# A change to a kernel

A Trainium2 kernel in Tile for eight cores. Each change is traced through the code before it is run; then its result is given, and at the end why.

## The inputs

From the reference program:

~~~python
D_MODEL = 1024
BATCH = 1
SEQ = 256
DEPTH = 2
DEC_BATCH = 1
DEC_SEQ = 2048
PAST_LEN = 512
GRID_W = 64
N_MIXERS = 2
N_CONV_LAYERS = (DEPTH + 1) // 2
N_NA_LAYERS = DEPTH // 2
CONV_WIDTH = D_MODEL
CONV_K = 31
N_HEADS = 16
HEAD_DIM = D_MODEL // N_HEADS
NA_WIDTH = N_HEADS * HEAD_DIM
NA_ROW_WIN = 8
NA_COL_WIN = 16
Q_BLOCK = 128
EPS = 1e-6
NEG_INF = -1e30
kernel_name = 'hybrid_conv_natten_prefix_dit_step'
_drawn_inputs = setup_float32
def setup_float32(seed: int = 0) -> dict:
    key = jax.random.key(0)
    ks = jax.random.split(key, 20)
    f32 = jnp.float32
    nrm = lambda k, shape, s: jax.random.normal(k, shape, f32) * s
    return {
        'x_prompt': nrm(ks[0], (BATCH, SEQ, D_MODEL), 1.0),
        'x_sample': nrm(ks[1], (DEC_BATCH, DEC_SEQ, D_MODEL), 1.0),
        'c': nrm(ks[2], (DEC_BATCH, D_MODEL), 1.0),
        'cache_k': nrm(ks[3], (DEC_BATCH, N_NA_LAYERS, PAST_LEN, N_HEADS, HEAD_DIM), 1.0),
        'cache_v': nrm(ks[4], (DEC_BATCH, N_NA_LAYERS, PAST_LEN, N_HEADS, HEAD_DIM), 1.0),
        'c_ctx': nrm(ks[5], (D_MODEL,), 1.0),
        'norm_g': 1.0 + nrm(ks[6], (DEPTH, D_MODEL), 0.02),
        'ada_w': nrm(ks[7], (DEPTH, D_MODEL, 3 * D_MODEL), 0.5 * D_MODEL ** -0.5),
        'ada_b': nrm(ks[8], (DEPTH, 3 * D_MODEL), 0.02),
        'conv_w_in': nrm(ks[9], (N_CONV_LAYERS, D_MODEL, 3 * CONV_WIDTH), D_MODEL ** -0.5),
        'conv_dw_w': nrm(ks[10], (N_CONV_LAYERS, CONV_K, CONV_WIDTH), CONV_K ** -0.5),
        'conv_dw_b': nrm(ks[11], (N_CONV_LAYERS, CONV_WIDTH), 0.02),
        'conv_ln_g': 1.0 + nrm(ks[12], (N_CONV_LAYERS, CONV_WIDTH), 0.02),
        'conv_ln_b': nrm(ks[13], (N_CONV_LAYERS, CONV_WIDTH), 0.02),
        'conv_w_out': nrm(ks[14], (N_CONV_LAYERS, CONV_WIDTH, D_MODEL), CONV_WIDTH ** -0.5),
        'na_w_in': nrm(ks[15], (N_NA_LAYERS, D_MODEL, 4 * NA_WIDTH), D_MODEL ** -0.5),
        'na_rpb': nrm(ks[16], (N_NA_LAYERS, N_HEADS, 2 * NA_ROW_WIN - 1, 2 * NA_COL_WIN - 1), 0.1),
        'na_w_out': nrm(ks[17], (N_NA_LAYERS, NA_WIDTH, D_MODEL), NA_WIDTH ** -0.5),
        'final_g': 1.0 + nrm(ks[18], (D_MODEL,), 0.02),
    }
def setup_float32(seed=0):
    import zlib
    import numpy as np
    out = dict(_drawn_inputs(seed))
    spreads = {}
    factors = {'cache_k': 5.229,
     'cache_v': 4.376,
     'norm_g': 2.965,
     'conv_dw_b': 8.0,
     'conv_ln_g': 8.0,
     'conv_ln_b': 8.0,
     'na_rpb': 64.0,
     'final_g': 8.202}
    for name, (base, spread) in spreads.items():
        noise = np.random.default_rng([zlib.crc32(name.encode()), seed]).standard_normal(out[name].shape)
        drawn = base * np.exp(spread * noise) if base else spread * noise
        out[name] = __import__('jax').numpy.asarray(drawn.astype(out[name].dtype))
    for name, factor in factors.items():
        out[name] = (out[name] * factor).astype(out[name].dtype)
    return out
def setup_inputs():
    return {k: jnp.asarray(v).astype(jnp.bfloat16) for k, v in setup_float32(0).items()}
~~~

## The kernel

This version passes the check below. Parts that the changes do not touch are left out, as marked.

~~~python
import ml_dtypes
import numpy as np
import concourse.bass as bass
from concourse import mybir
BF = mybir.dt.bfloat16
F32 = mybir.dt.float32
AF = mybir.ActivationFunctionType
OP = mybir.AluOpType
AX = mybir.AxisListType
CORES = ("core_a", "core_b", "hbm")
GROUPS = [list(range(8))]
EPS = 1e-6
XW = 352
CW = 320
TW = 288
ND = [12] * 7 + [6]
RT = [(0, 11), (4, 15), (12, 15), (20, 12)]
RTYPE = [0, 1, 1, 2]
TY_ROW = [(4, 11), (0, 15), (0, 12)]
COL0 = [0, 8, 24, 32]
TY_COL = [16, 8, 0]
CTYPE = [0, 1, 1, 2]
TYOFF = {}
# ... lines 24 to 26 left out
        TYOFF[(_a, _b)] = _o
# ... lines 28 to 37 left out
def _mask_table():
# ... lines 39 to 41 left out
    for a in range(3):
        rt = reps_r[a]
        k0 = RT[rt][0]
        for b in range(3):
            nr = RT[rt][1]
            j = reps_c[b]
            nr = (nr + 3) // 4 * 4
# ... lines 49 to 61 left out
def kernel(tc, ins, outs):
    nc = tc.nc
    V, S, T, G, SY = nc.vector, nc.scalar, nc.tensor, nc.gpsimd, nc.sync
# ... lines 65 to 73 left out
    st_all = ExitStack()
    with st_all:
        P = st_all.enter_context(tc.tile_pool(name="persist", bufs=1))
        pss = ExitStack()
        PSX = [pss.enter_context(tc.tile_pool(name="ps", bufs=8, space=bass.MemoryType.PSUM, reuse_waits="tile"))]
        def ps(shape, dt=F32, name="ps"):
            return PSX[0].tile(shape, dt, name=name, tag="ps")
        x1T = P.tile([128, 8, TW], F32, name="x1T")
        AD = [P.tile([128, 2, 24], F32, name=f"AD{l}") for l in range(2)]
        GS = [P.tile([128, 2, 8], F32, name=f"GS{l}") for l in range(2)]
        vecs = P.tile([128, 48], F32, name="vecs")
        wnq = P.tile([128, 8, 4, 128], BF, name="wnq")
        h1 = [P.tile([128, 8, w], BF, name=f"h1{i}") for i, w in enumerate((128, 160))]
        OWN = [(0, 128), (128, 288)]
        ident = P.tile([128, 128], BF, name="ident")
        identf = P.tile([48, 48], F32, name="identf")
        ones = P.tile([128, 128], BF, name="ones")
        kcl = P.tile([128, 4, 128], BF, name="kcl")
        vc = P.tile([128, 4, 2, 65], BF, name="vc")
        edget = P.tile([128, 2], F32, name="edget")
        epst = P.tile([128, 1], F32, name="epst")
        warm2 = P.tile([128, 1], F32, name="warm2")
        l0s = ExitStack()
        L0 = l0s.enter_context(tc.tile_pool(name="l0", bufs=1))
        es = ExitStack()
        E = es.enter_context(tc.tile_pool(name="early", bufs=1))
        PE, DVE, ACT, SP = (mybir.EngineType.PE, mybir.EngineType.DVE, mybir.EngineType.Activation, mybir.EngineType.SP)
# ... lines 101 to 119 left out
        xT = L0.tile([128, 8, XW], BF, name="xT")
# ... lines 121 to 123 left out
        def load_adaw(l):
            adaw.append(E.tile([128, 8, 384], BF, name="adaw", tag="adaw", bufs=1))
# ... lines 126 to 131 left out
        def ada_send(l, pa):
            arow = E.tile([2, 384], F32, name="arow", tag="arow", bufs=1)
            agat.append(E.tile([2, 8, 384], F32, name="agat", tag="agat", bufs=1))
            V.tensor_tensor(out=arow[:], in0=pa[:], in1=adab[:, l, :], op=OP.add)
            with tc.collective(replica_groups=GROUPS, shared_outs=[agat[l][:]], sems=1) as cc:
                inc = cc.remote_dma_broadcast_einops(agat[l][:], arow[:], remote_sem=cc.sems[0], repeat="R p f -> S p R f")
                cc.wait_inc(cc.sems[0], inc, acquire=[agat[l][:]])
# ... lines 139 to 164 left out
        with tc.manual_schedule(engines={PE, DVE, ACT, SP}):
# ... lines 166 to 211 left out
            wz = L0.tile([128, 8, 1024], BF, name="wz", tag="w", bufs=3)
# ... lines 213 to 236 left out
            h0 = xh
            for k in range(8):
                for s, (a, b) in enumerate([(0, 288), (288, 352)]):
                    if k in (2, 5, 7):
                        S.activation(out=h0[:, k, a:b], in_=xh[:, k, a:b], func=AF.Identity, scale=GS[0][:, s, k:k + 1],
                                     bias=AD[0][:, s, k:k + 1])
# ... lines 243 to 251 left out
            S.copy(xT[:, :, 272:352], px[2][:, :, 16:96])
            diag_v(1, 0, 10)
            diag_s(1, 10, 19)
        u = L0.tile([128, 8, XW], BF, name="u")
        v = L0.tile([128, 8, CW], BF, name="v")
        zs = L0.tile([128, 8, CW], BF, name="zs")
        vq = L0.tile([128, 8, CW], BF, name="vq")
        pcs, accs = {}, {}
        def ab(m):
            pa_ = ps([128, XW], name="pa_")
            pb_ = ps([128, XW], name="pb_")
            for k in range(8):
                T.matmul(pb_[:], lhsT=wb[:, k, m * 128:(m + 1) * 128], rhs=h0[:, k, :], start=(k == 0), stop=(k == 7))
            for k in range(8):
                T.matmul(pa_[:], lhsT=wa[:, k, m * 128:(m + 1) * 128], rhs=h0[:, k, :], start=(k == 0), stop=(k == 7))
            sg = L0.tile([128, XW], F32, name="sg", tag="sg", bufs=2)
            S.activation(out=sg[:], in_=pb_[:], func=AF.Tanh, scale=0.5)
            V.scalar_tensor_tensor(out=u[:, m, :], in0=sg[:], scalar=1.0, in1=pa_[:], op0=OP.add, op1=OP.mult)
        def conv(m):
            pc = ps([128, CW], name="pc")
            pcs[m] = pc
            for i, t in enumerate(range(ND[m], 31)):
                T.matmul(pc[:], lhsT=dg[m][:, i, :], rhs=u[:, m, 1 + t:1 + t + CW], start=(t == ND[m]), stop=(t == 30))
        def tap(m, t):
            if t == 0:
                accs[m] = L0.tile([128, CW], F32, name="acc", tag="acc", bufs=3)
                V.tensor_scalar(out=accs[m][:], in0=u[:, m, 1:1 + CW], scalar1=wdw[:, m:m + 1], scalar2=vecs[:, 16 + m:17 + m],
                                op0=OP.mult, op1=OP.add)
            else:
                V.scalar_tensor_tensor(out=accs[m][:], in0=u[:, m, 1 + t:1 + t + CW], scalar=wdw[:, t * 8 + m:t * 8 + m + 1],
                                       in1=accs[m][:], op0=OP.mult, op1=OP.add)
        def taps(m):
            for i in range(6):
                if m > 0:
                    tap(m - 1, 6 + i)
                if m < 8:
                    tap(m, i)
        def vfin(m):
            V.tensor_tensor(out=v[:, m, :], in0=pcs[m][:], in1=accs[m][:], op=OP.add)
            S.activation(out=vq[:, m, :], in_=v[:, m, :], func=AF.Square)
# ... lines 292 to 345 stand in the diff
                                                     remote_sem=cc.sems[0], repeat="R p f -> S p R f")
                cc.wait_inc(cc.sems[0], inc, acquire=[H[i][:]])
        with tc.manual_schedule(engines={PE, DVE, ACT}):
            pmu = ps([128, CW], name="pmu")
            pms = ps([128, CW], name="pms")
            for m in range(8):
                ab(m)
                if m >= 1:
                    conv(m - 1)
                if m >= 2:
                    stats(m - 2)
# ... lines 357 to 359 left out
                if m < 6:
                    diag_s(m + 2, 6 if m == 0 else 0, 31 - ND[m + 2])
                if m >= 1:
                    vfin(m - 1)
                if m == 1:
                    ada_send(1, ada_rows(1))
                    ada_recv(1)
                if m == 3:
                    ada_params(1)
                    es.close()
# ... lines 370 to 375 stand in the diff
            for g in range(4):
# ... lines 377 to 410 stand in the diff
        l1s = ExitStack()
        r2s = ExitStack()
        R2 = r2s.enter_context(tc.tile_pool(name="r2", bufs=1, side="right", reuse_waits="tile"))
# ... lines 414 to 439 stand in the diff
        KcP = L1.tile([128, 512], BF, name="KcP")
        Kca = [L1.tile([128, 512], BF, name=f"Kca{h}") for h in range(2)]
        for h in range(2):
            G.memset(Kca[h][64:128, :], 0.0)
            G.memset(Kca[h][64:65, :], 1.0)
        QT = [L1.tile([128, 4, 4, 128], BF, name=f"QT{h}") for h in range(2)]
        for h in range(2):
            G.memset(QT[h][64 - h * 64:128 - h * 64, :, :, :], 0.0)
        Qa = [L1.tile([128, 2048], BF, name=f"Qa{h}") for h in range(2)]
        KT = L1.tile([128, 2048], BF, name="KT")
        Kb = [L1.tile([128, 4, 32, 32], BF, name=f"Kb{h}") for h in range(2)]
        ZT = L1.tile([128, 2048], BF, name="ZT")
        ZP = L1.tile([128, 256], BF, name="ZP")
        QP = L1.tile([128, 256], BF, name="QP")
        KP = L1.tile([128, 256], BF, name="KP")
        VP = L1.tile([128, 2, 2, 65], BF, name="VP")
        kv = L1.tile([128, 2, 2, 128], BF, name="kv")
        Vn = R2.tile([128, 16, 2, 65], BF, name="Vn")
        Vb = L1.tile([128, 4, 8, 2, 65], BF, name="Vb")
        G.memset(Vn[:, :, :, 64:65], 1.0)
        G.memset(VP[:, :, :, 64:65], 1.0)
        for h in range(2):
            G.memset(Qa[h][64:128, :], 0.0)
            G.memset(Kb[h][64:128, :, :, :], 0.0)
            G.memset(Kb[h][64:65, :, :, :], 1.0)
        HP = R2.tile([128, 8, 8, 32], BF, name="HP")
        HPf = HP[:].rearrange("p k r t -> p k (r t)")
# ... lines 467 to 473 stand in the diff
        def kproj(a, i):
            p = proj(1, lambda k: H[a][:, 4 * i:4 * i + 4, k, 0:128], 512)
            S.copy(halfview(KT[:, :], a)[:, 4 * i:4 * i + 4, :], p[:].rearrange("p (r c) -> p r c", c=128))
            for h in range(2):
                for j in range(4):
                    src = KT[h * 64:(h + 1) * 64, :].rearrange("p (r a w c) -> p r a w c", a=2, w=2, c=64)
                    dst = Kb[h][0:64, j, :, :].rearrange("p (r a w) c -> p r a w c", a=2, w=2)
                    V.tensor_copy(out=dst[:, 4 * i:4 * i + 4, a, :, :], in_=src[:, 4 * i:4 * i + 4, a, :, COL0[j]:COL0[j] + 32])
        def qproj(a, i):
            p = proj(0, lambda k: H[a][:, 4 * i:4 * i + 4, k, 0:128], 512)
            for h in range(2):
                S.mul(halfview(Qa[h][0:64, :], a)[:, 4 * i:4 * i + 4, :],
                      p[h * 64:(h + 1) * 64, :].rearrange("p (r c) -> p r c", c=128), 0.125)
            for r in range(4):
                rr = 4 * i + r
                pin = p[:, r * 128:(r + 1) * 128].rearrange("p (w j c) -> p j w c", w=2, j=4)
                q0 = (rr % 2) * 64 + a * 32
                for h in range(2):
                    hp = slice(h * 64, h * 64 + 64)
                    V.tensor_scalar_mul(QT[h][hp, :, rr // 2, q0:q0 + 32].rearrange("p j (w c) -> p j w c", w=2), pin[hp], 0.125)
        def zproj1(a, i):
# ... lines 495 to 501 stand in the diff
        def vblocks(a):
            for j in range(4):
# ... lines 504 to 565 stand in the diff
            u, h = i // 2, i % 2
            j, rt = u // 4, u % 4
            k0, nr = RT[rt]
            return u, h, j, rt, k0, nr, TYOFF[(RTYPE[rt], CTYPE[j])], (nr + 3) // 4
        def a_score(i, which):
            u, h, j, rt, k0, nr, o, nch = geo(i)
            t = PS.tile([128, 512], F32, name="s" + which, tag="s", bufs=3)
            if which == "c":
                T.matmul(t[:], lhsT=QT[h][:, j, rt, :], rhs=KcP[:], start=True, stop=True)
            else:
                T.matmul(t[:, 0:nr * 32], lhsT=QT[h][:, j, rt, :],
                         rhs=KT[:, :].rearrange("p (r c) -> p r c", c=64)[:, k0:k0 + nr, COL0[j]:COL0[j] + 32],
                         start=True, stop=True)
            st[("s" + which, i)] = t
        def a_max1(i):
            m2 = A.tile([128, 1], F32, name="m2", bufs=4)
            V.tensor_reduce(out=m2[:], in_=st.pop(("sc", i))[:], axis=AX.X, op=OP.max, negate=True)
            st[("m2", i)] = m2
        def a_max2(i):
            u, h, j, rt, k0, nr, o, nch = geo(i)
            W = nr * 32
            mm = A.tile([128, 1], BF, name="mm", bufs=4)
            tt = A.tile([128, 480], BF, name="tt", bufs=2)
            V.tensor_tensor_reduce(out=tt[:, 0:W], in0=st.pop(("sl", i))[:, 0:W], in1=biasT[:, h, o:o + W], scale=-1.0,
                                   scalar=st.pop(("m2", i))[:], op0=OP.add, op1=OP.min, accum_out=mm[:])
            st[("mm", i)] = mm
        def qrow(i):
            u, h, j, rt, k0, nr, o, nch = geo(i)
            return Qa[h][:, rt * 512:(rt + 1) * 512].rearrange("p (r c) -> p r c", c=64)[:, :, j * 16:(j + 1) * 16]
        def a_mrow(i):
            pn = PS.tile([128, 128], F32, name="pn", tag="m", bufs=1)
            T.matmul(pn[0:1, :], lhsT=st.pop(("mm", i))[:], rhs=ident[:], start=True, stop=True)
            S.copy(qrow(i)[64:65, :, :], pn[0:1, :].rearrange("p (r c) -> p r c", c=16))
        def a_exp(i):
            u, h, j, rt, k0, nr, o, nch = geo(i)
            lc = PS.tile([128, 4, 128], F32, name="lc", tag="d", bufs=2)
            for c_ in range(nch):
                T.matmul(lc[:, c_, :], lhsT=biasT[:, h, o + c_ * 128:o + c_ * 128 + 128], rhs=ident[:], start=True, stop=False)
                T.matmul(lc[:, c_, :], lhsT=Kb[h][:, j, k0 + 4 * c_:k0 + 4 * c_ + 4, :].rearrange("p r c -> p (r c)"), rhs=qrow(i),
                         start=False, stop=True)
            pl_ = A.tile([128, 4, 128], BF, name="pl_", bufs=3)
            S.activation(out=pl_[:, 0:nch, :], in_=lc[:, 0:nch, :], func=AF.Exp)
            cc_ = PS.tile([128, 4, 128], F32, name="cc", tag="d", bufs=2)
            for c_ in range(4):
                T.matmul(cc_[:, c_, :], lhsT=Kca[h][:, c_ * 128:(c_ + 1) * 128], rhs=qrow(i), start=True, stop=True)
            pcx = A.tile([128, 4, 128], BF, name="pcx", bufs=3)
            S.activation(out=pcx[:], in_=cc_[:], func=AF.Exp)
            st[("p", i)] = (pl_, pcx)
        def a_av(i):
            u, h, j, rt, k0, nr, o, nch = geo(i)
            if h == 0:
                st[("po", u)] = PS.tile([128, 2, 65], F32, name="po2", tag="o", bufs=2)
            po2 = st[("po", u)]
            pl_, pcx = st.pop(("p", i))
            for c_ in range(nch):
                T.matmul(po2[:, h, :], lhsT=pl_[:, c_, :], rhs=Vb[:, j, k0 // 4 + c_, h, :], start=(c_ == 0), stop=False)
            for c_ in range(4):
                T.matmul(po2[:, h, :], lhsT=pcx[:, c_, :], rhs=vc[:, c_, h, :], start=False, stop=(c_ == 3))
        def a_norm1(po2):
            rc = A.tile([128, 2], F32, name="rc", bufs=4)
            V.reciprocal(out=rc[:], in_=po2[:, :, 64])
            return rc
        def a_norm2(po2, rc):
            at = A.tile([128, 128], BF, name="at", bufs=3)
            V.tensor_tensor(out=at[:].rearrange("p (h d) -> p h d", h=2), in0=po2[:, :, 0:64],
                            in1=rc[:].unsqueeze(2).to_broadcast([128, 2, 64]), op=OP.mult)
            return at
        def a_pt(u):
            pt = PS.tile([128, 128], BF, name="pt", tag="m", bufs=1)
            T.transpose(pt[:], st.pop(("at", u))[:], ident[:])
            st[("pt", u)] = pt
        def a_gate(u, half):
            j, rt = u // 4, u % 4
            pt = st[("pt", u)]
            r = 2 * rt + half
            z = ZT[:, r * 256:(r + 1) * 256].rearrange("p (r c) -> p r c", c=64)[:, :, j * 16:(j + 1) * 16]
            jj = j % 2
            V.tensor_tensor(out=GT[j // 2][:, r, 0:128].rearrange("p (r c) -> p r c", c=32)[:, :, jj * 16:(jj + 1) * 16],
# ... lines 644 to 662 stand in the diff
            po2 = PS.tile([128, 2, 65], F32, name="po2", tag="o", bufs=2)
            d["t"] = []
            for h in range(2):
                ptp = PS.tile([128, 2, 128], BF, name="ptp", tag="d", bufs=2)
                for c_ in range(2):
                    T.transpose(ptp[:, c_, :], d["p"][h][:, c_ * 128:(c_ + 1) * 128], ident[:])
                pts = A.tile([128, 2, 128], BF, name="pts", bufs=2)
                S.copy(pts[:], ptp[:])
                d["t"].append(pts)
            for h in range(2):
                for c_ in range(2):
                    T.matmul(po2[:, h, :], lhsT=d["t"][h][:, c_, :], rhs=VP[:, c_, h, :], start=(c_ == 0), stop=(c_ == 1))
            d["at"] = a_norm2(po2, a_norm1(po2))
        def p_out(t):
            d = st.pop(("p", t))
            pt = PS.tile([128, 128], BF, name="pt", tag="m", bufs=1)
            T.transpose(pt[:], d["at"][:], ident[:])
            V.tensor_tensor(out=GT[0][:, 4 * t:4 * t + 4, 128:160], in0=pt[:].rearrange("p (r c) -> p r c", r=4),
                            in1=ZP[:, t * 128:(t + 1) * 128].rearrange("p (r c) -> p r c", r=4), op=OP.mult)
        def a2a(i):
# ... lines 683 to 704 stand in the diff
            for i in range(NI + 4):
                u = i // 2
                if i + 1 < NI:
                    a_mrow(i + 1)
                if i + 3 < NI:
                    a_score(i + 3, "c")
                if i % 2 == 0 and 0 <= u - 2 < 16:
                    a_pt(u - 2)
                if i < NI:
                    a_exp(i)
                if i + 2 < NI:
                    a_max1(i + 2)
                if i % 2 == 1 and 0 <= u - 1 < 16:
                    st[("rc", u - 1)] = a_norm1(st[("po", u - 1)])
# ... lines 719 to 722 left out
                if i % 2 == 1 and 0 <= u - 1 < 16:
                    st[("at", u - 1)] = a_norm2(st.pop(("po", u - 1)), st.pop(("rc", u - 1)))
# ... lines 725 to 733 left out
        pss.close()
        PSX[0] = pss.enter_context(tc.tile_pool(name="psf", bufs=8, space=bass.MemoryType.PSUM, reuse_waits="tile"))
        YG = [F.tile([128, 8, 1024], BF, name=f"YG{i}") for i in range(2)]
        YPG = F.tile([32, 8, 1024], BF, name="YPG")
        Y = [F.tile([128, 1024], BF, name=f"Y{i}") for i in range(2)]
        YP = F.tile([32, 1024], BF, name="YP")
        def fin(hf):
            n = (160, 128)[hf]
            y1 = F.tile([128, 8, 160], F32, name="y1", tag="y1", bufs=1)
            sq2 = F.tile([128, 8, 160], BF, name="sq2", tag="sq2", bufs=1)
            yT = F.tile([128, 8, 160], BF, name="yT", tag="yT", bufs=1)
            f1 = F.tile([128, 160], F32, name="f1", tag="f1", bufs=2)
            for m in range(8):
                po = ps([128, 160], name="po")
# ... lines 748 to 764 left out
            py = ps([128, 8, 128], BF, name="py")
# ... lines 766 to 770 left out
                py = ps([32, 8, 128], BF, name="py")
# ... lines 772 to 774 left out
        def send(hf):
            with tc.collective(replica_groups=GROUPS, shared_outs=[YG[hf][:], YPG[:]] if hf == 0 else [YG[hf][:]], sems=2) as cc:
                i1 = cc.remote_dma_broadcast_einops(YG[hf][:], Y[hf][:], remote_sem=cc.sems[0], repeat="R p f -> S p R f")
                if hf == 0:
                    i2 = cc.remote_dma_broadcast_einops(YPG[:], YP[:], remote_sem=cc.sems[1], repeat="R p f -> S p R f")
                    cc.wait_inc(cc.sems[1], i2, acquire=[YPG[:]])
                cc.wait_inc(cc.sems[0], i1, acquire=[YG[hf][:]])
# ... lines 782 to 792 left out
~~~

## The check

Each version is built for the chip and then run in the instruction-level simulator with its race detector on. The run must end, and the outputs must be finite and agree with the reference within bounds. A version can fail by a data race, a semaphore race, a deadlock, NaN or inf, wrong values, a read of memory that it has not written, or a refusal by the build. The simulator fills memory that was never written with NaN and refuses most reads of bytes that still belong to an earlier tile. Tile gives a tile its slot at its first write; tiles of one tag take their slots in the order in which the code first writes them, while other ready work may be reordered; a deadlock over slots is found when the kernel is built.

## Change 1, to the kernel above

~~~diff
--- before.py
+++ after.py
@@ -292,54 +292,82 @@
         def stats(k):
             T.matmul(pmu[:], lhsT=ones[:], rhs=v[:, k, :], start=(k == 0), stop=(k == 7))
             T.matmul(pms[:], lhsT=ones[:], rhs=vq[:, k, :], start=(k == 0), stop=(k == 7))
-        def zproj(m, a, b):
-            pz = ps([128, CW], name="pz")
-            for k in range(8):
-                T.matmul(pz[:, 0:b - a], lhsT=wz[:, k, m * 128:(m + 1) * 128], rhs=h0[:, k, 16 + a:16 + b],
-                         start=(k == 0), stop=(k == 7))
-            S.activation(out=zs[:, m, a:b], in_=pz[:, 0:b - a], func=AF.Silu)
         mu = L0.tile([128, CW], F32, name="mu")
-        mu2 = L0.tile([128, CW], F32, name="mu2")
-        rs1 = L0.tile([128, CW], F32, name="rs1")
+        mu2 = rs1 = None
         r1t = L0.tile([128, TW], F32, name="r1t")
         sq1 = vq
+        t2 = u
         HALF = [((0, 128), [(0, 0, 128, 0, 16)]),
                 ((128, CW), [(0, 0, 128, 128, 144), (1, 160, 192, 256, 304)])]
-        def ln_apply(k, a, b):
-            t1 = L0.tile([128, CW], F32, name="t1", tag="t1", bufs=3)
-            V.tensor_tensor(out=t1[:, a:b], in0=v[:, k, a:b], in1=mu[:, a:b], op=OP.subtract)
-            V.tensor_tensor(out=t1[:, a:b], in0=t1[:, a:b], in1=rs1[:, a:b], op=OP.mult)
-            t2 = L0.tile([128, CW], BF, name="t2", tag="t2", bufs=3)
-            S.activation(out=t2[:, a:b], in_=t1[:, a:b], func=AF.Silu, scale=vecs[:, 24 + k:25 + k], bias=vecs[:, 32 + k:33 + k])
-            V.tensor_tensor(out=zs[:, k, a:b], in0=t2[:, a:b], in1=zs[:, k, a:b], op=OP.mult)
-        def outproj(m, hf):
+        pzs, t1s, pos, xns = {}, {}, {}, {}
+        def zmm(hf, m0, nm):
+            a, b = HALF[hf][0]
+            pz = ps([128, nm, b - a], name="pz")
+            for i in range(nm):
+                for k in range(8):
+                    T.matmul(pz[:, i, :], lhsT=wz[:, k, (m0 + i) * 128:(m0 + i + 1) * 128], rhs=h0[:, k, 16 + a:16 + b],
+                             start=(k == 0), stop=(k == 7))
+            pzs[(hf, m0)] = (pz, nm)
+        def zsil(hf, m0):
+            a, b = HALF[hf][0]
+            pz, nm = pzs.pop((hf, m0))
+            S.activation(out=zs[:, m0:m0 + nm, a:b], in_=pz[:], func=AF.Silu)
+        def ln_sub(hf, k0):
+            a, b = HALF[hf][0]
+            t1 = L0.tile([128, 4, b - a], F32, name="t1", tag=f"t1{hf}", bufs=2)
+            t1s[(hf, k0)] = t1
+            V.tensor_tensor(out=t1[:], in0=v[:, k0:k0 + 4, a:b], in1=mu[:, a:b].unsqueeze(1).to_broadcast([128, 4, b - a]), op=OP.subtract)
+        def ln_mul(hf, k0):
+            a, b = HALF[hf][0]
+            t1 = t1s[(hf, k0)]
+            V.tensor_tensor(out=t1[:], in0=t1[:], in1=rs1[:, a:b].unsqueeze(1).to_broadcast([128, 4, b - a]), op=OP.mult)
+        def ln_silu(hf, k):
+            a, b = HALF[hf][0]
+            S.activation(out=t2[:, k, a:b], in_=t1s[(hf, k // 4 * 4)][:, k % 4, :], func=AF.Silu, scale=vecs[:, 24 + k:25 + k],
+                         bias=vecs[:, 32 + k:33 + k])
+        def zmul(hf, k0):
+            a, b = HALF[hf][0]
+            V.tensor_tensor(out=zs[:, k0:k0 + 4, a:b], in0=t2[:, k0:k0 + 4, a:b], in1=zs[:, k0:k0 + 4, a:b], op=OP.mult)
+        def outproj(hf, m0, nm):
             (a, b), segs = HALF[hf]
-            po = ps([128, CW], name="po")
-            for k in range(8):
-                T.matmul(po[:, 0:b - a], lhsT=wo[:, k, m * 128:(m + 1) * 128], rhs=zs[:, k, a:b], start=(k == 0), stop=(k == 7))
-            for s, c0, c1, d, x0 in segs:
-                V.scalar_tensor_tensor(out=x1T[:, m, d:d + c1 - c0], in0=po[:, c0:c1], scalar=AD[0][:, s, 16 + m:17 + m],
-                                       in1=xT[:, m, x0:x0 + c1 - c0], op0=OP.mult, op1=OP.add)
+            po = ps([128, nm, b - a], name="po")
+            for i in range(nm):
+                m = m0 + i
+                for k in range(8):
+                    T.matmul(po[:, i, :], lhsT=wo[:, k, m * 128:(m + 1) * 128], rhs=zs[:, k, a:b], start=(k == 0), stop=(k == 7))
+                for s, c0, c1, d, x0 in segs:
+                    V.scalar_tensor_tensor(out=x1T[:, m, d:d + c1 - c0], in0=po[:, i, c0:c1], scalar=AD[0][:, s, 16 + m:17 + m],
+                                           in1=xT[:, m, x0:x0 + c1 - c0], op0=OP.mult, op1=OP.add)
+        def sq(hf, m0, nm, eng):
             d0, d1 = OWN[hf]
-            S.activation(out=sq1[:, m, d0:d1], in_=x1T[:, m, d0:d1], func=AF.Square)
-        def norm1(hf):
+            xv = x1T[:, m0:m0 + nm, d0:d1]
+            if eng is S:
+                S.activation(out=sq1[:, m0:m0 + nm, d0:d1], in_=xv, func=AF.Square)
+            else:
+                eng.tensor_tensor(out=sq1[:, m0:m0 + nm, d0:d1], in0=xv, in1=xv, op=OP.mult)
+        def norm_r(hf):
             d0, d1 = OWN[hf]
             pq = ps([128, TW], name="pq")
             for k in range(8):
                 T.matmul(pq[:, d0:d1], lhsT=ones[:], rhs=sq1[:, k, d0:d1], start=(k == 0), stop=(k == 7))
             S.activation(out=r1t[:, d0:d1], in_=pq[:, d0:d1], func=AF.Abs_reciprocal_sqrt, bias=epst[:, 0:1])
-            for k in range(8):
-                xn = L0.tile([128, TW], BF, name="xn", tag="xn", bufs=3)
-                V.tensor_tensor(out=xn[:, d0:d1], in0=x1T[:, k, d0:d1], in1=r1t[:, d0:d1], op=OP.mult)
-                for s, (a, b) in enumerate([(d0, min(d1, 256)), (256, d1)]):
-                    if b <= a:
-                        continue
-                    if k % 2 and s == 0:
-                        S.activation(out=h1[hf][:, k, a - d0:b - d0], in_=xn[:, a:b], func=AF.Identity,
-                                     scale=GS[1][:, s, k:k + 1], bias=AD[1][:, s, k:k + 1])
-                    else:
-                        V.tensor_scalar(out=h1[hf][:, k, a - d0:b - d0], in0=xn[:, a:b], scalar1=GS[1][:, s, k:k + 1],
-                                        scalar2=AD[1][:, s, k:k + 1], op0=OP.mult, op1=OP.add)
+        def norm_x(hf, k0):
+            d0, d1 = OWN[hf]
+            xn = xns[(hf, k0)] = u[:, k0:k0 + 4, d0:d1]
+            V.tensor_tensor(out=xn, in0=x1T[:, k0:k0 + 4, d0:d1],
+                            in1=r1t[:, d0:d1].unsqueeze(1).to_broadcast([128, 4, d1 - d0]), op=OP.mult)
+        def norm_h(hf, k):
+            d0, d1 = OWN[hf]
+            xn = xns[(hf, k // 4 * 4)]
+            for s, (a, b) in enumerate([(d0, min(d1, 256)), (256, d1)]):
+                if b <= a:
+                    continue
+                if k % 4 == 3 and s == 0:
+                    S.activation(out=h1[hf][:, k, a - d0:b - d0], in_=xn[:, k % 4, a - d0:b - d0], func=AF.Identity,
+                                 scale=GS[1][:, s, k:k + 1], bias=AD[1][:, s, k:k + 1])
+                else:
+                    V.tensor_scalar(out=h1[hf][:, k, a - d0:b - d0], in0=xn[:, k % 4, a - d0:b - d0], scalar1=GS[1][:, s, k:k + 1],
+                                    scalar2=AD[1][:, s, k:k + 1], op0=OP.mult, op1=OP.add)
         def gather(i):
             with tc.collective(replica_groups=GROUPS, shared_outs=[H[i][:]], sems=1) as cc:
                 inc = cc.remote_dma_broadcast_einops(H[i][:].rearrange("p r k t -> p r (k t)"), h1[i][:].rearrange("p k t -> p (k t)"),
@@ -370,6 +398,16 @@
                     hrs = ExitStack()
                     R = hrs.enter_context(tc.tile_pool(name="hr", bufs=1, side="right", reuse_waits="tile"))
                     H = [R.tile([128, 8, 8, w], BF, name=f"H{i}") for i, w in enumerate((128, 160))]
+                    tb = R.tile([16, 37, 48], BF, name="tb")
+                    G.memset(tb[:], 0.0)
+                    rsrc = ins["na_rpb"]
+                    for q in range(16):
+                        SY.dma_start(out=tb[q:q + 1, 4:34, q + 1:q + 32], in_=rsrc.rearrange("o h a c -> o (h a) c"))
+                    base = R.tile([128, 2, 720], BF, name="base")
+                    for r in range(8):
+                        for h in range(2):
+                            SY.dma_start(out=base[r * 16:(r + 1) * 16, h, :],
+                                         in_=tb[:, 15 * h + 7 - r:15 * h + 22 - r, :].rearrange("q a b -> q (a b)"))
             wo = L0.tile([128, 8, 1024], BF, name="wo", tag="w", bufs=3)
             SY.dma_start(out=wo[:], in_=wosrc)
             nsrc = ins["na_w_in"][0].rearrange("(k p) (g n) -> p k g n", p=128, g=4)
@@ -377,34 +415,77 @@
                 SY.dma_start(out=wnq[:, :, g, :], in_=nsrc[:, :, g, bass.ds(pid * 128, 128)])
             conv(7)
             vfin(7)
+            S.activation(out=warm2[:], in_=vq[:, 7, 0:1], func=AF.Abs_reciprocal_sqrt, scale=0.0, bias=epst[:, 0:1])
             stats(6)
-            for m in range(3):
-                zproj(m, 0, 128)
+            zmm(0, 0, 4)
             stats(7)
-            for m in range(3, 8):
-                zproj(m, 0, 128)
-            V.tensor_copy(out=mu[:], in_=pmu[:])
-            S.activation(out=warm2[:], in_=zs[:, 7, 0:1], func=AF.Abs_reciprocal_sqrt, scale=0.0, bias=epst[:, 0:1])
-            S.activation(out=mu2[:], in_=pmu[:], func=AF.Square)
-            V.scalar_tensor_tensor(out=mu2[:], in0=mu2[:], scalar=-1.0, in1=pms[:], op0=OP.mult, op1=OP.add)
-            S.activation(out=rs1[:], in_=mu2[:], func=AF.Abs_reciprocal_sqrt, bias=epst[:, 0:1])
-            S.activation(out=warm2[:], in_=rs1[:, 0:1], func=AF.Silu)
-            for k in range(8):
-                ln_apply(k, 0, 128)
-            for m in range(8):
-                zproj(m, 128, CW)
-            for m in range(8):
-                outproj(m, 0)
-            norm1(0)
+            zmm(0, 4, 4)
+            zmm(1, 0, 2)
+            zmm(1, 2, 2)
+            mu2 = L0.tile([128, XW], F32, name="mu2", tag="sg", bufs=2)
+            rs1 = L0.tile([128, XW], F32, name="rs1", tag="sg", bufs=2)
+            for a, b in ((0, 128), (128, CW)):
+                V.tensor_copy(out=mu[:, a:b], in_=pmu[:, a:b])
+                S.activation(out=mu2[:, a:b], in_=pmu[:, a:b], func=AF.Square)
+            ln_sub(0, 0)
+            for a, b in ((0, 128), (128, CW)):
+                V.scalar_tensor_tensor(out=mu2[:, a:b], in0=mu2[:, a:b], scalar=-1.0, in1=pms[:, a:b], op0=OP.mult, op1=OP.add)
+                S.activation(out=rs1[:, a:b], in_=mu2[:, a:b], func=AF.Abs_reciprocal_sqrt, bias=epst[:, 0:1])
+            S.activation(out=warm2[:], in_=rs1[:, 128:129], func=AF.Silu)
+            ln_sub(0, 4)
+            ln_mul(0, 0)
+            ln_mul(0, 4)
+            for k0 in (0, 4):
+                zsil(0, k0)
+                for k in range(k0, k0 + 4):
+                    ln_silu(0, k)
+            ln_sub(1, 0)
+            zmul(0, 0)
+            ln_mul(1, 0)
+            zmul(0, 4)
+            ln_sub(1, 4)
+            outproj(0, 0, 4)
+            for k in range(4):
+                ln_silu(1, k)
+            sq(0, 0, 4, S)
+            ln_mul(1, 4)
+            S.activation(out=warm2[:], in_=sq1[:, 3, 0:1], func=AF.Abs_reciprocal_sqrt, scale=0.0, bias=epst[:, 0:1])
+            outproj(0, 4, 4)
+            zmm(1, 4, 2)
+            sq(0, 4, 2, V)
+            sq(0, 6, 2, V)
+            norm_r(0)
+            zmm(1, 6, 2)
+            S.activation(out=warm2[:], in_=r1t[:, 0:1], func=AF.Silu)
+            norm_x(0, 0)
+            norm_x(0, 4)
+            for k in range(8):
+                norm_h(0, k)
             gather(0)
-            S.activation(out=warm2[:], in_=r1t[:, 0:1], func=AF.Silu)
-            for k in range(8):
-                ln_apply(k, 128, CW)
-            for m in range(8):
-                outproj(m, 1)
-            norm1(1)
+            for m0 in (0, 2):
+                zsil(1, m0)
+            zmul(1, 0)
+            for k in range(4, 8):
+                ln_silu(1, k)
+            for m0 in (4, 6):
+                zsil(1, m0)
+            zmul(1, 4)
+            for m0 in range(0, 8, 2):
+                outproj(1, m0, 2)
+                sq(1, m0, 2, S)
+            S.activation(out=warm2[:], in_=sq1[:, 5, 128:129], func=AF.Abs_reciprocal_sqrt, scale=0.0, bias=epst[:, 0:1])
+            norm_r(1)
+            norm_x(1, 0)
+            for k in range(4):
+                norm_h(1, k)
+            norm_x(1, 4)
+            for k in range(4, 8):
+                norm_h(1, k)
+            S.activation(out=warm2[:], in_=r1t[:, 128:129], func=AF.Silu)
             gather(1)
         l0s.close()
+        pss.close()
+        PS = pss.enter_context(tc.tile_pool(name="psa", bufs=2, space=bass.MemoryType.PSUM, reuse_waits="tile"))
         M = st_all.enter_context(tc.tile_pool(name="mid", bufs=1, reuse_waits="tile"))
         GT = [M.tile([128, 8, w], BF, name=f"GT{i}") for i, w in enumerate((160, 128))]
         GR = [M.tile([128, 8, w], BF, name=f"GR{i}") for i, w in enumerate((160, 128))]
@@ -414,26 +495,15 @@
         L1 = l1s.enter_context(tc.tile_pool(name="l1", bufs=1, reuse_waits="tile"))
         wno = M.tile([128, 8, 1024], BF, name="wno")
         biasT = M.tile([128, 2, BTOT], BF, name="biasT")
-        tb = R2.tile([16, 37, 48], BF, name="tb")
-        G.memset(tb[:], 0.0)
-        rsrc = ins["na_rpb"]
-        for q in range(16):
-            SY.dma_start(out=tb[q:q + 1, 4:34, q + 1:q + 32], in_=rsrc.rearrange("o h a c -> o (h a) c"))
-        base = R2.tile([128, 2, 720], BF, name="base")
-        for r in range(8):
-            for h in range(2):
-                SY.dma_start(out=base[r * 16:(r + 1) * 16, h, :],
-                             in_=tb[:, 15 * h + 7 - r:15 * h + 22 - r, :].rearrange("q a b -> q (a b)"))
         for h in range(2):
             SY.dma_start(out=biasT[:, h, :], in_=mask_d[:, :])
-        for h in range(2):
-            for a in range(3):
-                r0, nr = TY_ROW[a]
-                for b in range(3):
-                    o = TYOFF[(a, b)]
-                    dst = biasT[:, h, o:o + nr * 32].rearrange("p (r c) -> p r c", c=32)
-                    srcv = base[:, h, :].rearrange("p (r c) -> p r c", c=48)[:, r0:r0 + nr, TY_COL[b]:TY_COL[b] + 32]
-                    G.tensor_tensor(out=dst, in0=dst, in1=srcv, op=OP.add)
+        def bias_sum(h, a):
+            r0, nr = TY_ROW[a]
+            for b in range(3):
+                o = TYOFF[(a, b)]
+                dst = biasT[:, h, o:o + nr * 32].rearrange("p (r c) -> p r c", c=32)
+                srcv = base[:, h, :].rearrange("p (r c) -> p r c", c=48)[:, r0:r0 + nr, TY_COL[b]:TY_COL[b] + 32]
+                V.tensor_tensor(out=dst, in0=dst, in1=srcv, op=OP.add)
         nosrc = ins["na_w_out"][0].rearrange("(k p) n -> p k n", p=128)
         for k in range(0, 8, 4):
             SY.dma_start(out=wno[:, k:k + 4, :], in_=nosrc[:, k:k + 4, :])
@@ -467,7 +537,7 @@
         def halfview(t, a):
             return t.rearrange("p (r a c) -> p r a c", a=2, c=128)[:, :, a, :]
         def proj(g, rhs, n):
-            p = ps([128, 512], name="pqk")
+            p = PS.tile([128, 512], F32, name="pqk", tag="s", bufs=3)
             for k in range(8):
                 T.matmul(p[:, 0:n], lhsT=wnq[:, k, g, :], rhs=rhs(k), start=(k == 0), stop=(k == 7))
             return p
@@ -495,7 +565,7 @@
             p = proj(3, lambda k: H[a][:, 4 * i:4 * i + 4, k, 0:128], 512)
             S.activation(out=halfview(ZT[:, :], a)[:, 4 * i:4 * i + 4, :], in_=p[:].rearrange("p (r c) -> p r c", c=128), func=AF.Silu)
         def vproj(a, r):
-            p = ps([128, 128], name="pvv")
+            p = PS.tile([128, 128], F32, name="pvv", tag="o", bufs=2)
             for k in range(8):
                 T.matmul(p[:], lhsT=H[a][:, r, k, 0:128], rhs=wnq[:, k, 2, :], start=(k == 0), stop=(k == 7))
             S.copy(Vn[:, 2 * r + a, :, 0:64], p[:].rearrange("p (h d) -> p h d", h=2))
@@ -504,62 +574,6 @@
                 for w in range(2):
                     src = Vn[w * 64 + COL0[j]:w * 64 + COL0[j] + 32, a::2, :, :]
                     SY.dma_start(out=Vb[(2 * a + w) * 32:(2 * a + w + 1) * 32, j, :, :, :], in_=src)
-        with tc.manual_schedule(engines={PE, DVE, ACT}):
-            pk = ps([128, 512], BF, name="pk")
-            for a in range(4):
-                T.transpose(pk[:, a * 128:(a + 1) * 128], kcl[:, a, :], ident[:])
-            V.tensor_copy(out=KcP[:], in_=pk[:])
-            for h in range(2):
-                V.tensor_copy(out=Kca[h][0:64, :], in_=pk[h * 64:(h + 1) * 64, :])
-            for i in range(2):
-                kproj(0, i)
-            for r in range(8):
-                vproj(0, r)
-            vblocks(0)
-            for i in range(2):
-                qproj(0, i)
-            for i in range(2):
-                zproj1(0, i)
-            for i in range(2):
-                kproj(1, i)
-            for r in range(8):
-                vproj(1, r)
-            vblocks(1)
-            for r in range(8):
-                V.tensor_copy(out=HP[:, :, r, :], in_=H[1][:, r, :, 128:160])
-            for t in range(2):
-                for g in range(2):
-                    p = ps([128, 128], name="pvv")
-                    for k in range(8):
-                        T.matmul(p[:], lhsT=HPf[:, k, t * 128:(t + 1) * 128], rhs=wnq[:, k, 1 + g, :], start=(k == 0), stop=(k == 7))
-                    V.tensor_copy(out=kv[:, t, g, :], in_=p[:])
-                    if g == 1:
-                        V.tensor_copy(out=VP[:, t, :, 0:64], in_=kv[:, t, 1, :].rearrange("p (h d) -> p h d", h=2))
-            p = proj(1, lambda k: HPf[:, k, :], 256)
-            S.copy(KP[:], p[:, 0:256])
-            p = proj(0, lambda k: HPf[:, k, :], 256)
-            S.mul(QP[:], p[:, 0:256], 0.125)
-            for i in range(2):
-                qproj(1, i)
-            p = proj(3, lambda k: HPf[:, k, :], 256)
-            S.activation(out=ZP[:], in_=p[:, 0:256], func=AF.Silu)
-            for i in range(2):
-                zproj1(1, i)
-            S.activation(out=warm2[:], in_=ZT[:, 2047:2048], func=AF.Exp)
-        kvg = L1.tile([128, 8, 512], BF, name="kvg")
-        with tc.collective(replica_groups=GROUPS, shared_outs=[kvg[:]], sems=1) as cc:
-            inc = cc.remote_dma_broadcast_einops(kvg[:], kv[:].rearrange("p t g c -> p (t g c)"),
-                                                 remote_sem=cc.sems[0], repeat="R p f -> S p R f")
-            cc.wait_inc(cc.sems[0], inc, acquire=[kvg[:]])
-        for t in range(2):
-            for g in range(2):
-                SY.dma_start(out=outs[2 + g][0, 0, t * 128:(t + 1) * 128].rearrange("p (r h) d -> p r (h d)", h=2),
-                             in_=kvg[:, :, t * 256 + g * 128:t * 256 + (g + 1) * 128])
-        r2s.close()
-        hrs.close()
-        F = st_all.enter_context(tc.tile_pool(name="fin", bufs=1, side="right", reuse_waits="tile"))
-        pss.close()
-        PS = pss.enter_context(tc.tile_pool(name="psa", bufs=2, space=bass.MemoryType.PSUM, reuse_waits="tile"))
         A = l1s.enter_context(tc.tile_pool(name="attn", bufs=2, reuse_waits="tile"))
         st = {}
         def geo(i):
@@ -644,19 +658,18 @@
                             in0=pt[:, half * 64:(half + 1) * 64].rearrange("p (r c) -> p r c", c=16), in1=z, op=OP.mult)
         def p_scores(t):
             d = st.setdefault(("p", t), {})
-            d["s"] = []
+            sp = PS.tile([128, 2, 256], F32, name="sp", tag="s", bufs=3)
             for h in range(2):
-                sp = PS.tile([128, 512], F32, name="sp", tag="s", bufs=3)
-                T.matmul(sp[:, 0:256], lhsT=QP[h * 64:(h + 1) * 64, t * 128:(t + 1) * 128], rhs=KP[h * 64:(h + 1) * 64, :], start=True, stop=True)
-                d["s"].append(sp)
+                T.matmul(sp[:, h, :], lhsT=QP[h * 64:(h + 1) * 64, t * 128:(t + 1) * 128], rhs=KP[h * 64:(h + 1) * 64, :], start=True, stop=True)
+            d["s"] = sp
         def p_softmax(t):
             d = st[("p", t)]
             d["p"] = []
+            mx = A.tile([128, 2], F32, name="mx", bufs=4)
+            V.tensor_reduce(out=mx[:], in_=d["s"][:], axis=AX.X, op=OP.max, negate=True)
             for h in range(2):
-                mx = A.tile([128, 1], F32, name="mx", bufs=4)
-                V.tensor_reduce(out=mx[:], in_=d["s"][h][:, 0:256], axis=AX.X, op=OP.max, negate=True)
                 pp_ = A.tile([128, 256], BF, name="pp_", bufs=4)
-                S.activation(out=pp_[:], in_=d["s"][h][:, 0:256], func=AF.Exp, bias=mx[:, 0:1])
+                S.activation(out=pp_[:], in_=d["s"][:, h, :], func=AF.Exp, bias=mx[:, h:h + 1])
                 d["p"].append(pp_)
         def p_av(t):
             d = st[("p", t)]
@@ -683,22 +696,84 @@
             with tc.collective(replica_groups=GROUPS, shared_outs=[GR[i][:]], sems=1) as cc:
                 inc = cc.remote_dma_broadcast_einops(GR[i][:], GT[i][:], remote_sem=cc.sems[0], rearrange="R p S f -> S p R f")
                 cc.wait_inc(cc.sems[0], inc, acquire=[GR[i][:]])
+        def cache_send():
+            with tc.collective(replica_groups=GROUPS, shared_outs=[kvg[:]], sems=1) as cc:
+                inc = cc.remote_dma_broadcast_einops(kvg[:], kv[:].rearrange("p t g c -> p (t g c)"),
+                                                     remote_sem=cc.sems[0], repeat="R p f -> S p R f")
+                cc.wait_inc(cc.sems[0], inc, acquire=[kvg[:]])
+            for t in range(2):
+                for g in range(2):
+                    SY.dma_start(out=outs[2 + g][0, 0, t * 128:(t + 1) * 128].rearrange("p (r h) d -> p r (h d)", h=2),
+                                 in_=kvg[:, :, t * 256 + g * 128:t * 256 + (g + 1) * 128])
+        def kvproj(t, g):
+            p = PS.tile([128, 128], F32, name="pvv", tag="o", bufs=2)
+            for k in range(8):
+                T.matmul(p[:], lhsT=HPf[:, k, t * 128:(t + 1) * 128], rhs=wnq[:, k, 1 + g, :], start=(k == 0), stop=(k == 7))
+            V.tensor_copy(out=kv[:, t, g, :], in_=p[:])
+            if g == 1:
+                V.tensor_copy(out=VP[:, t, :, 0:64], in_=kv[:, t, 1, :].rearrange("p (h d) -> p h d", h=2))
+        kvg = L1.tile([128, 8, 512], BF, name="kvg")
         with tc.manual_schedule(engines={PE, DVE, ACT}):
+            pk = PS.tile([128, 512], BF, name="pk", tag="d", bufs=2)
+            for a in range(4):
+                T.transpose(pk[:, a * 128:(a + 1) * 128], kcl[:, a, :], ident[:])
+            V.tensor_copy(out=KcP[:], in_=pk[:])
+            for h in range(2):
+                V.tensor_copy(out=Kca[h][0:64, :], in_=pk[h * 64:(h + 1) * 64, :])
+            for i in range(2):
+                kproj(0, i)
+                bias_sum(i, 0)
+            for r in range(8):
+                vproj(0, r)
+            vblocks(0)
+            for i in range(2):
+                qproj(0, i)
+                bias_sum(i, 1)
+            for i in range(2):
+                zproj1(0, i)
+                bias_sum(i, 2)
+            for r in range(8):
+                V.tensor_copy(out=HP[:, :, r, :], in_=H[1][:, r, :, 128:160])
+            for i in range(2):
+                kproj(1, i)
+            p = proj(3, lambda k: HPf[:, k, :], 256)
+            S.activation(out=ZP[:], in_=p[:, 0:256], func=AF.Silu)
+            for i in range(2):
+                zproj1(1, i)
+            S.activation(out=warm2[:], in_=ZT[:, 2047:2048], func=AF.Exp)
+            p = proj(1, lambda k: HPf[:, k, :], 256)
+            S.copy(KP[:], p[:, 0:256])
+            p = proj(0, lambda k: HPf[:, k, :], 256)
+            S.mul(QP[:], p[:, 0:256], 0.125)
+            for r in range(4):
+                vproj(1, r)
             p_scores(0)
+            p_scores(1)
             p_softmax(0)
-            p_scores(1)
             p_softmax(1)
-            p_av(0)
-            p_av(1)
+            for r in range(4, 8):
+                vproj(1, r)
+            vblocks(1)
+            qproj(1, 0)
             for i in range(2):
                 for w in "cl":
                     a_score(i, w)
                 a_max1(i)
                 a_max2(i)
-                if i == 0:
-                    p_out(0)
-                    p_out(1)
-                    a_mrow(0)
+            qproj(1, 1)
+            for t in range(2):
+                for g in range(2):
+                    kvproj(t, g)
+            a_mrow(0)
+            p_av(0)
+            p_av(1)
+            cache_send()
+        r2s.close()
+        hrs.close()
+        F = st_all.enter_context(tc.tile_pool(name="fin", bufs=1, side="right", reuse_waits="tile"))
+        with tc.manual_schedule(engines={PE, DVE, ACT}):
+            p_out(0)
+            p_out(1)
             a_score(2, "c")
             a_score(2, "l")
             NI = 32
~~~

### Trace

**Step 1. Hunks, in order.**
- Layer 0 tail: `zproj`, `ln_apply`, `outproj` and `norm1` become batched helpers. `pz` and `po` become `[128, nm, b-a]` in tag "ps". `mu2` and `rs1` move to tag "sg". `t2` and `xn` alias `u`, and `sq1` aliases `vq`.
- `tb` and `base` move from `R2` to `R`.
- The tail of the second manual block is reordered. `pss.close()` and `PS` move ahead of layer 1.
- The bias sum moves from `G` to `V` as `bias_sum(h, a)`.
- `proj` takes tag "s", `vproj` tag "o", `pk` tag "d".
- `A` opens before `r2s` and `hrs` close.
- `p_scores` puts both heads in one `sp [128, 2, 256]`; `mx` becomes `[128, 2]`.
- Layer 1 projections interleave with the first scores. `kvproj` and `cache_send` are new; `F` opens between two manual blocks.

**Step 2. Do the batched PSUM tiles fit one bank, and do their groups clear each other?** `zmm(0, 0, 4)` gives 4*128*4 = 2048 bytes, exactly one bank; `zmm(1, 0, 2)` gives 2*192*4 = 1536. Group i=0 ends with `stop=(k == 7)` before i=1 issues `start`. The clear touches bits and not data, and nothing accumulates onto i=0 afterwards. In `outproj`, DVE reads `po[:, 0, ...]` while PE goes on to i=1; these are two engines on one tensor, which Tile serialises by bank. All these matmuls contract 128 partitions, so a single row tile is involved.

**Step 3. Can the eight "ps" slots close a cycle?** At the fourth `zmm`, `pmu`, `pms` and four `pz` are held, six in all; `vfin(7)` has already read the last `pc`. `po` for `outproj(0, 0, 4)` and `(0, 4, 4)` makes eight if nothing has been freed. `zmm(1, 4, 2)` can take the bank of `pz(0, 0)`, read by `zsil(0, 0)` earlier on ACT, or that of `pmu`, read before `ln_sub(0, 0)`. `pq` and `zmm(1, 6, 2)` follow with `pms` and `pz(0, 4)` also free. `pz(1, 0)` and `pz(1, 2)` wait for `zsil` after `norm_h(0, ·)`, which needs only `norm_r(0)`, earlier on PE. No cycle appears.

**Step 4. Aliases on `u` and `vq`.** `ln_silu(0, k)` writes `u[:, k, 0:128]`. The conv and tap reads of `u` lie earlier, and tile history orders them. `zmul(0, ·)` reads that range on DVE before `norm_x(0, ·)` overwrites it there. `ln_silu(1, k)` writes 128:320; `zmul(1, 4)` reads it before `norm_x(1, 0)` writes 128:288. `sq` writes `vq` after `stats(7)` read it. For hf=1, `norm_h` uses 0:128 and 128:160 of a 160-wide view, matching `h1[1]`. Every read finds written bytes.

**Step 5. Names and "sg" slots.** `rs1` starts as `None` and is rebound in the same function scope before the first `ln_mul`, so the closure sees the tile. `mu2` and `rs1` are the third and fourth from the end-of-loop `sg` pair; `sg` of m=6 and m=7 are read by `u` writes already issued. Column 128:129 of `rs1` is written by the second loop trip. The order holds.

**Step 6. Space.** Layer 0 scratch: old `t1`, `t2`, `xn`, `mu2`, `rs1` took 3840+1920+1728+2560 = 10048 bytes; the new `t1` tags take 4096+6144 = 10240. `R` grows by 3552+2880 = 6432. The diag tiles are left out, so the layer 0 total cannot be formed. Later, `A` sits beside `R` and `R2`, about 43.3+8.3 KB, and then, as formerly, beside `F` at about 66.8 KB. PSUM in `PS` is s 3 + d 2 + o 2 + m 1 = 8 banks. Nothing printed overflows.

**Step 7. Are the biases complete before use?** `bias_sum(i, 0)`, `(i, 1)`, `(i, 2)` for i in 0, 1 cover all six (h, a) pairs. They precede `a_max2(0)` on DVE. Both inputs start at partition 0. Each touches SBUF only, so DVE may run it.

**Step 8. Early scores.** `a_score(0)` and `(1)` have j=0, rt=0. `qproj(a, i)` writes `rr // 2` in {2i, 2i+1}, so `qproj(0, 0)` and `qproj(1, 0)` fill both halves of rt=0. `KT` is full after `kproj(1, 1)`. `HP` is copied before its first projection, and `kvproj` fills `VP` before `p_av`. Tag "s" holds two `sp` tiles, drained by the two `p_softmax` calls, which need only earlier PE work. Tag "m" sees `a_mrow(0)`, then the two `p_out` tiles, each drained in turn.

**Step 9. The merged `sp`.** The old code wrote `sp = PS.tile([128, 512], ...)` inside the head loop, one bank per head. The new one writes, for h in 0, 1:
`T.matmul(sp[:, h, :], lhsT=QP[h * 64:(h + 1) * 64, ...], rhs=KP[h * 64:(h + 1) * 64, :], ...)`.
Bytes: 2*256*4 = 2048, both heads in one bank, columns 0:256 and 256:512, all four quadrants. Operands: h=0 starts at partition 0 with K=64, h=1 at partition 64. The Trainium skill's TensorE page says the row tile follows the start partition of `lhsT`/`rhs`, and that matmuls in distinct row groups run concurrently, a few ns apart. So h=0 occupies rows 0–63 and h=1 rows 64–127 of the array.

**Step 10. Does anything order the two writes?** Nothing stands between them on PE: no read of `sp` until `p_softmax(0)`, after `p_scores(1)`. Tile gives two TensorE instructions queue order only, and names writes from different row tiles into one bank as the case where that is not enough. In-order completion does not help, since the two streams overlap while both write. The Trainium skill's PSUM page states that different row tiles cannot access the same bank at the same time, that software must synchronise them, and that such writes into one bank × quadrant raise `PSUM_COLLISION`. Disjoint columns do not help, because the conflict is by bank × quadrant. With 256 fp32 columns each, the overlap is long. The same pair occurs for t=1. This is an unordered PSUM bank conflict.

**Step 11. The rest, briefly.** `V.tensor_reduce` over `[128, 2, 256]` along X gives `[128, 2]`, and the bias takes column h. `po2`, `lc` and `cc_` also put several groups in one bank, but their operands span 128 partitions. `cache_send` reads `kv` after all four `kvproj`. `base` in `R` is read before `hrs.close()`.

**Step 12. Weighing.** The build should accept the slots and shapes as far as printed lines show, and no cycle was found. The one fault is step 10: two row tiles writing one `sp` bank with no order, present on every schedule because the pair is adjacent on PE. It is expected to be reported as a PSUM conflict by the race detector, ahead of any value comparison. The remaining doubt is the unseen layer 0 space.

Verdict before the run: it fails with a data race (chance of passing: 7 in 100).

### Result

The version failed with a data race.

~~~text
concourse.bass_interp.WorkerRaceCondition: Worker process crashed during simulation: 1 (exit code 1), 2 (exit code 1), 3 (exit code 1), 4 (exit code 1), 5 (exit code 1), 6 (exit code 1), 7 (exit code 1), 8 (exit code 1)
Worker 1 raised bass_rust.PsumBankConflict: PSUM bank conflict (core 0): PE WRITE(sp_1822) and the earlier PE WRITE(sp_1822) both use PSUM bank 4, partitions 0-31, and nothing orders them: the earlier instruction is PE instruction #1696 and engine PE is only synchronized with PE instructions through #1662. PSUM collision: two Tensor Engine matmuls from different row tiles (stationary operands at SBUF partitions 0 and 64, tiling mode 64x128) write the same PSUM bank quadrant (partitions 0-127 and 0-127) without ordering. The PE array runs different row tiles of one tiling mode concurrently; on  [cut]
Prior Instruction I-1823 :  PE Matmult out=[dt.float32@sp_1822_set:[[512, 128], [1, 256]]] in=[dt.bfloat16@KP_1459_set:[[256, 64], [1, 256]], dt.bfloat16@QP_1458_set:[[256, 64], [1, 128]]] start_tensor_calc=True stop_tensor_calc=True tile_size=(64, 128) tile_position=(0, 0) ldweights=False  layer=timed_kernel
Current Instruction I-1824 :  PE Matmult out=[dt.float32@sp_1822_set+256:[[512, 128], [1, 256]]] in=[dt.bfloat16@KP_1459_set+16384:[[256, 64], [1, 256]], dt.bfloat16@QP_1458_set+16384:[[256, 64], [1, 128]]] start_tensor_calc=True stop_tensor_calc=True tile_size=(64, 128) tile_position=(64, 0) ldweights=False  update:S[PE_88]+=2 layer=timed_kernel
Prior Instruction Traceback:
File "kernel.py", line 750, in kernel
p_scores(0)
File "kernel.py", line 663, in p_scores
T.matmul(sp[:, h, :], lhsT=QP[h * 64:(h + 1) * 64, t * 128:(t + 1) * 128], rhs=KP[h * 64:(h + 1) * 64, :], start=True, stop=True)
~~~

## Trying a fix

Steps 9 and 10 found this fault. The message names `p_scores(0)`: I-1823 at tile_position (0, 0) and I-1824 at (64, 0) both write `sp_1822`, PSUM bank 4, and PE is synchronized only through #1662 while the earlier write is #1696. The heads need separate banks.

~~~diff
--- before.py
+++ after.py
@@ -659,16 +659,17 @@
         def p_scores(t):
             d = st.setdefault(("p", t), {})
-            sp = PS.tile([128, 2, 256], F32, name="sp", tag="s", bufs=3)
+            d["s"] = []
             for h in range(2):
-                T.matmul(sp[:, h, :], lhsT=QP[h * 64:(h + 1) * 64, t * 128:(t + 1) * 128], rhs=KP[h * 64:(h + 1) * 64, :], start=True, stop=True)
-            d["s"] = sp
+                sp = PS.tile([128, 256], F32, name="sp", tag="sd"[h], bufs=(3, 2)[h])
+                T.matmul(sp[:], lhsT=QP[h * 64:(h + 1) * 64, t * 128:(t + 1) * 128], rhs=KP[h * 64:(h + 1) * 64, :], start=True, stop=True)
+                d["s"].append(sp)
         def p_softmax(t):
             d = st[("p", t)]
             d["p"] = []
             mx = A.tile([128, 2], F32, name="mx", bufs=4)
-            V.tensor_reduce(out=mx[:], in_=d["s"][:], axis=AX.X, op=OP.max, negate=True)
             for h in range(2):
+                V.tensor_reduce(out=mx[:, h:h + 1], in_=d["s"][h][:], axis=AX.X, op=OP.max, negate=True)
                 pp_ = A.tile([128, 256], BF, name="pp_", bufs=4)
-                S.activation(out=pp_[:], in_=d["s"][:, h, :], func=AF.Exp, bias=mx[:, h:h + 1])
+                S.activation(out=pp_[:], in_=d["s"][h][:], func=AF.Exp, bias=mx[:, h:h + 1])
                 d["p"].append(pp_)
         def p_av(t):
~~~

Head 0 stays in tag "s" and head 1 moves to tag "d", so the two row tiles never share a live bank. Two calls of `p_scores` use two of three "s" slots and both "d" slots; `pk` is drained before, and `ptp` comes after the softmax reads. The total stays 8 banks. The remaining risk is a second fault after the first scores, in the early `a_score` calls, the `cache_send` order or the pool closes, which this crash hid. Chance of passing: 84 in 100.

The patched version passed the check.

The run confirms that separate banks for the two heads cure the fault; it was not run on a chip. Separate banks are not the only cure: what the rule asks is that the two writes to one bank × quadrant be ordered. The patch gives up the shared `sp` tile and the single `V.tensor_reduce` per `p_softmax` call, which becomes one per head. The two-column `mx` and the order of the calls stay. The pass of the whole version bears out the slots of tags "s" and "d", but proves no other hunk by itself. The printed code shows no other place to mend.

## Why change 1 failed

The rule comes from the TensorE and PSUM pages of the Trainium skill: matmuls in different row tiles run concurrently, and two row tiles may not write one PSUM bank × quadrant at once, so software must order them. The same QP/KP slices stood in the passing kernel, where `sp` was allocated inside the head loop and each head had its own bank. A chip would be harmed: the PSUM page gives error 1004 as measured for such writes at four or more columns.

The trace in hindsight. The forecast was right. Steps 9 and 10 decided it, and they hold: the 2048-byte tile, start partitions 0 and 64, and nothing ordering the two writes.

Recounted: 10048 and 10240 bytes of layer 0 scratch, 6432 bytes of growth in `R`, 66.8 KB for the printed tiles of `F`, and 8 banks in `PS` all hold.

Step 6 rested on left-out lines for the layer 0 total. The patched version leaves those tiles as they were, so its pass settles that doubt, along with the "ps" slots of step 3 and the aliases of step 4, as far as the check goes. Its pass also covers the early scores of step 8, with the second head's scores now in tag "d". That t=1 would conflict likewise follows from the code; no run reached it.

To carry over. When the outputs of matmuls in different row tiles, such as K=64 operands at partitions 0 and 64, are merged into one PSUM tile, check that the row tiles do not end up writing the same bank × quadrant unordered. Disjoint columns and queue order are not enough.
